# A change to a kernel

A Trainium2 kernel in raw Bass. Each change is traced through the code before it is run; then its result is given, and at the end why.

## The inputs

From the reference program:

~~~python
D_MODEL = 2048
BATCH = 1
SEQ = 256
DEPTH = 1
CHUNK = 64
Q_BLOCK = 128
ROPE_THETA = 10000.0
EPS = 1e-6
MIX_WIDTH = D_MODEL
HEAD_DIM = 128
A_WIDTH = MIX_WIDTH // 2
B_WIDTH = MIX_WIDTH - A_WIDTH
A_HEADS = A_WIDTH // HEAD_DIM
B_HEADS = B_WIDTH // HEAD_DIM
IDX_HEADS = 16
IDX_DIM = 64
TOPK_MAX = 256
SPLITS = (A_WIDTH, A_WIDTH, A_WIDTH, A_WIDTH, IDX_HEADS * IDX_DIM, IDX_DIM, IDX_HEADS,
          B_WIDTH, B_WIDTH, B_WIDTH, B_WIDTH)
N_IN = sum(SPLITS)
DEPTH_2 = 2
N_A = DEPTH_2 // 2
N_B = DEPTH_2 - N_A
POOL_WINDOWS = (2, 4, 8, 16)
N_POOL_GROUPS = len(POOL_WINDOWS)
POOL_GROUP = D_MODEL // N_POOL_GROUPS
N_DIFF_HEADS = D_MODEL // 256
DIFF_HEAD_DIM = D_MODEL // N_DIFF_HEADS // 2
V_HEAD_DIM = 2 * DIFF_HEAD_DIM
ROT_DIM = DIFF_HEAD_DIM // 4
ROPE_THETA_2 = 500000.0
D_FF = -(-8 * D_MODEL // (3 * 256)) * 256
_drawn_inputs = setup_inputs
def setup_inputs(seed=0):
    out = dict(first_inputs(seed))
    for name, value in second_inputs(seed + 1).items():
        if name != "x":
            out[name + "_2"] = value
    return out
def setup_inputs(seed=0):
    import zlib
    import numpy as np
    out = dict(_drawn_inputs(seed))
    spreads = {}
    factors = {'norm_g': 6.629,
     'q_norm_g': 8.0,
     'k_norm_g': 8.0,
     'idx_k_norm_g': 8.0,
     'hgrn_lb_logits': 8.0,
     'hgrn_norm_g': 27.035,
     'lambda_k1_2': 200.0,
     'lambda_k2_2': 200.0,
     'norm_mix_pre_2': 8.0,
     'norm_mix_post_2': 8.0,
     'norm_ffn_pre_2': 6.196,
     'norm_ffn_post_2': 8.0,
     'pool_scale_2': 6.328,
     'kv_norm_2': 8.0,
     'subln_gain_2': 38.973,
     'lambda_q1_2': 8.0}
    for name, (base, spread) in spreads.items():
        noise = np.random.default_rng([zlib.crc32(name.encode()), seed]).standard_normal(out[name].shape)
        drawn = base * np.exp(spread * noise) if base else spread * noise
        out[name] = jnp.asarray(drawn.astype(out[name].dtype))
    for name, factor in factors.items():
        out[name] = (out[name] * factor).astype(out[name].dtype)
    return out
~~~

## The kernel

This version passes the check below. Parts that the changes do not touch are left out, as marked.

~~~python
import numpy as np
import concourse.bass as bass
from concourse import mybir
F32 = mybir.dt.float32
F32R = mybir.dt.float32r
I32 = mybir.dt.int32
ALU = mybir.AluOpType
ACT = mybir.ActivationFunctionType
AX = mybir.AxisListType
P = 128
D = 2048
KT = D // P
T = 256
TT = T // P
HALF = 512
# ... lines 16 to 23 left out
FF = 5632
FT = FF // P
FG = FF // HALF
# ... lines 27 to 34 left out
RING = 5
SEVEN = ((3, 6, 9, 12, 15), (3, 6, 9, 12, 15))
HI_SLOTS = 4
SLAB = 2048
# ... lines 39 to 78 left out
def build(nc, t_in, out):
# ... lines 80 to 85 left out
    raw = at("raw", [P, RING, SLAB], RAW0)
# ... lines 87 to 98 left out
    CHAINED = 2
    gu_side = [at(f"gu_side{i}", [P, 2, 4, P], kb) for i, kb in enumerate((G0 + 40, G0 + 36))]
    gu_side_r = [at(f"gu_side_r{i}", [P, 2, 4, P], kb, F32R) for i, kb in enumerate((G0 + 40, G0 + 36))]
    tsum = at("tsum", [P, 2, 4, HALF], X0)
# ... lines 103 to 111 left out
    I_Q, A_Q, A_K, A_V, A_G, R_F, R_Q, R_I, R_G = 0, 1, 2, 3, 4, 5, 6, 0, 8
# ... lines 113 to 237 left out
    S = Stage
    st_q1 = S("quarter1", 4, 2, 2, 2, HALF, 2, wide(w_in, FIRST), h)
    st_q2 = S("quarter2", 4, 2, 2, 2, HALF, 2, wide(w_in, FIRST, 2), h, k0=KT // 4)
    st_first = S("first", 2, 4, 2, 2, HALF, 2, wide(w_in, FIRST[4:]), h)
# ... lines 242 to 246 left out
    st_gu = [S(f"gu{l}", FG, 8, 2, 2, HALF, 2, ffn_src(l), h, gain=(N_FFN0, N_FFN1)[l]) for l in range(2)]
# ... lines 248 to 255 left out
    for st in (st_rest, st_out, st_pool, st_gu[0], st_down[0], st_k, st_q, st_v, st_o, st_gu[1], st_down[1]):
        for g in range(st.groups):
            paired = st in st_gu and g >= CHAINED
# ... lines 259 to 264 left out
    number = {(st.name, g, s): m for m, (st, g, s) in enumerate(slabs)}
    N_SLABS = len(slabs)
    N_FRONT = number["out", 0, 0]
    def is_part(m):
        return slabs[m][2] in ("A", "B", "C", "D")
# ... lines 270 to 274 left out
        st, g, s = slabs[m]
        return st_down.index(st) if st in st_down and s in SEVEN[g] else None
# ... lines 277 to 280 left out
    def sums_before(m):
        return sum(2 * is_sums(i) + 4 * (slabs[i][2] == "A") for i in range(m))
    def gu_no(l, g):
        return (FG - CHAINED) * l + g - CHAINED
# ... lines 285 to 290 left out
    for m, (st, g, s) in enumerate(slabs):
        if s == "A":
# ... lines 293 to 299 left out
    for j, (st, g, s) in enumerate(RAWS):
        landings[j % RING] += 0 if isinstance(s, str) else 32
        LANDED.append(landings[j % RING])
    PARTS = {"A": (("raw", 0), ("sum", 1)), "B": (("sum", 0), ("raw", 2)), "C": (("sum", 2), ("raw", 3)), "D": (("sum", 3),)}
    def pair_order(st, g):
        return (0, 1) if place(st, g, 0) < place(st, g, 1) else (1, 0)
    def raw_pair(of, st, g, q):
        a, b = sorted(place(st, g, i) for i in range(2))
        return of[:, a:b + 1:b - a, q * HALF:(q + 1) * HALF]
    def part_source(of_raw, of_sum, st, g, kind, q):
        return raw_pair(of_raw, st, g, q) if kind == "raw" else of_sum[:, :, q, :]
    MIX_DONE = max(SEVEN[0]) + 1
    def gu_loaded(l, g, b):
        return 8 + l * (FG - CHAINED + 2) + max(g - CHAINED + 1, 0) if b else 8 + 2 * l
    def down_loaded(l, g, b):
        return gu_loaded(l, FG - 1, b) + g + 1
# ... lines 316 to 328 left out
        st, g, s = slabs[m]
# ... lines 330 to 332 left out
    def ada_slot(a):
        if a < 4:
            return raw[:, 1 + a]
# ... lines 336 to 358 left out
    for st, g, s in slabs:
        if (s in (0, "A") or st is st_pool) and st is not st_small:
# ... lines 361 to 407 left out
    sums_made, side_made, side_hi_made, acc_paused = (
        sem(n) for n in ("sums_made", "side_made", "side_hi_made", "acc_paused"))
# ... lines 410 to 432 left out
    turn_no = {"quarter1": 0, "quarter2": 0, "first": 0, "second": 0, "small": 0, "rest": 0, "out": 1, "pool": 2, "gu0": 3, "k": 4, "q": 4, "v": 4,
# ... lines 434 to 471 left out
        if (st.name, g, b) in done_no:
# ... lines 473 to 477 left out
    LOADED = {}
# ... lines 479 to 482 left out
    def bank(st, g, b):
        return (wk if st in st_gu and g % 2 else acc)[:, b, :]
# ... lines 485 to 498 left out
    def _(sp):
# ... lines 500 to 520 left out
        def fetch_x(l):
            sp.wait_ge(slab_used, number[st_gu[l].name, FG - 1, "D"] + 1)
            for t in range(TT):
                sp.dma_start(x[:, t], x_kept[:, t]).then_inc(x_fetched, 16)
        for m, (st, g, s) in enumerate(RAWS):
            if st in st_gu:
                l = st_gu.index(st)
# ... lines 528 to 553 left out
            for part in range(2):
                src, (a, b), how = st.src(g, s, part)
                if how is None:
                    dst = raw[:, r, a:b]
                elif how == "part":
                    dst = raw[:, r, :].rearrange("p (k h n) -> p k h n", k=2, h=2)[:, :, part, :]
                else:
                    dst = raw[:, r, a:b].rearrange("p (k n) -> p k n", n=how)
# ... lines 562 to 569 left out
    def _(pe):
        def product(st, g, s, tokens=range(TT), between=None):
# ... lines 572 to 574 left out
            if st.lhs is gt:
                pe.wait_ge(g_ready, 2 * FG * (st is st_down[1]) + s + 1)
# ... lines 577 to 587 left out
            for t in tokens:
# ... lines 589 to 594 left out
                for n in ([s] if st is st_pool else range(st.halves)):
# ... lines 596 to 603 left out
                    for kk in range(st.kt):
# ... lines 605 to 608 left out
                        if st is st_pool:
                            k, first, last, a = (2 * g + s) * 4 + kk, kk == 0, kk == 3, kk * HALF
                        else:
                            k, a = st.k(s, kk), (kk * st.halves + n) * st.width
                            first, last = s == 0 and kk == 0, s == st.slabs - 1 and kk == st.kt - 1
                            first = first and (st.name, g, b) not in LOADED
# ... lines 615 to 618 left out
                        pe.matmul(o, l_hi, w_hi[:, c], start=first, stop=False, skip_group_check=loaded)
# ... lines 620 to 647 left out
        def first_products(st, turn, banks_read=None, between=None):
# ... lines 649 to 662 left out
        def turns(turn, first, last):
            def fill():
                for i in range(first, last):
                    turn(i)
            return fill
        def in_pairs(turn, first, last):
            left = list(range(first, last))
# ... lines 670 to 673 left out
        def skewed_end(st, g, between, ahead=2):
# ... lines 675 to 679 left out
        def skewed_start(st, turn, turned=2):
# ... lines 681 to 986 left out
        def seven(l, g, s):
# ... lines 988 to 991 left out
            def add(o, lhs, slab, q, first=False, last=False):
                c = slice(q * HALF, (q + 1) * HALF)
                w_hi, w_lo = hi[:, slab % HI_SLOTS, c], lo[:, place(*slabs[slab]), c]
                pe.matmul(o, lhs[0], w_hi, start=first, stop=False)
                pe.matmul(o, lhs[0], w_lo, start=False, stop=False)
                return pe.matmul(o, lhs[1], w_hi, start=False, stop=last)
            first, last = s == min(SEVEN[g]), s == max(SEVEN[g])
            pe.wait_ge(slab_split, m + 1)
            pe.wait_ge(g_ready, 2 * FG * (l + 1) if first else 2 * FG * l + s + 1)
            add(wk[:, 0, :], gt(k0, 0), m, 0, first, last)
# ... lines 1002 to 1004 left out
            add(wk[:, 3, :], s3, m, 1, first, last).then_inc(slab_used, 1)
            pe.wait_ge(slab_split, m + 2)
            add(wk[:, 1, :], s1, m + 1, 0, first, last)
            add(wk[:, 2, :], s2, m + 1, 1, first, last)
            add(acc[:, 2, :], gt(k1, 1), m + 1, 2).then_inc(slab_used, 1)
        def gu_part(l, g, s, t, n):
            st = st_gu[l]
            m, b = number[st.name, g, s], st.bank(t, n)
            o = bank(st, g, b)
            for kk in range(st.kt):
# ... lines 1015 to 1018 left out
                pe.matmul(o, l_hi, w_hi, start=False, stop=False, skip_group_check=g >= CHAINED)
                pe.matmul(o, l_hi, w_lo, start=False, stop=False, skip_group_check=g >= CHAINED)
                mm = pe.matmul(o, l_lo, w_hi, start=False, stop=last, skip_group_check=g >= CHAINED)
# ... lines 1022 to 1025 left out
        def gu_product(l, g, s):
            pe.wait_ge(slab_split, number[st_gu[l].name, g, s] + 1)
# ... lines 1028 to 1032 left out
        def gu_pair(l, g):
            st, i = st_gu[l], gu_no(l, g)
# ... lines 1035 to 1042 left out
            def add(o, lhs, part, block, first=False, read=False):
                kind, q = PARTS[part][block]
                out = []
                for p in range(2):
                    c = (2 * block + at_i[p]) * HALF
                    w_hi = hi[:, m[part] % HI_SLOTS, c:c + HALF]
                    w_lo = lo[:, place(st, g, p), q * HALF:(q + 1) * HALF] if kind == "raw" else tsum_lo[:, at_i[p], q, :]
                    pe.matmul(o, lhs[p][0], w_hi, start=first and p == 0, stop=False, skip_group_check=True)
# ... lines 1051 to 1055 left out
            pe.wait_ge(slab_split, m["A"] + 1)
            pe.wait_ge(side_made, GU_SIDES[l] + 6)
            pe.wait_ge(acc_free[0], use[st.name, g, 0] - 1)
            add(x0, tiles(0, 0), "A", 0, True, True)[1].then_inc(chain_made, 1)
# ... lines 1060 to 1062 left out
            add(x2, sides(1), "A", 1, read=True)[1].then_inc(chain_made, 1)
# ... lines 1064 to 1066 left out
            first, second = add(x3, sides(0), "B", 0, True, True)
            first.then_inc(slab_used, 1)
            second.then_inc(chain_made, 1)
            add(x0, tiles(1, 0), "B", 1)[1].then_inc(slab_used, 1)
            pe.wait_ge(slab_split, m["C"] + 1)
            pe.wait_ge(chain_copied, 2 * i + 1)
            add(x2, sides(2), "C", 0, read=True)[1].then_inc(chain_made, 1)
            pe.wait_ge(acc_loaded[1], gu_loaded(l, g, 1))
            add(x1, sides(3), "C", 1)[1].then_inc(slab_used, 1)
            pe.wait_ge(slab_split, m["D"] + 1)
            pe.wait_ge(chain_copied, 2 * i + 2)
            add(x2, tiles(1, 1), "D", 0)[1].then_inc(slab_used, 1)
# ... lines 1079 to 1083 left out
        def ffn(l):
            st = st_gu[l]
            def turn_last_gated():
                for t in range(TT):
                    pe.wait_ge(*free_at(st, FG - 1, t, 1))
# ... lines 1089 to 1098 left out
            for g in range(1, CHAINED):
                for s in range(st.slabs - (g == CHAINED - 1)):
                    product(st, g, s)
            for g in range(CHAINED, FG):
                gu_pair(l, g)
                for s in range(2, st.slabs - (g < FG - 1)):
# ... lines 1105 to 1129 left out
                ins.then_inc(d_scored, 1)
        def d_turns(hd):
            pe.wait_ge(d_combined, 2 * hd + 2)
            if hd >= 2:
                pe.wait_ge(d_wT, hd - 1)
            for c, (t, kb) in enumerate(HEAD_BLOCKS):
                ins = pe.transpose(wk[:, 2 + hd % 2, c * P:(c + 1) * P],
                                   w2[:, (2 * hd + t) % 4, kb * P:(kb + 1) * P], ident[:])
            ins.then_inc(d_wturned, 1)
        def d_values(hd):
            if hd == 0:
                pe.wait_ge(d_masked, TT * DIFF_H)
            if hd in (2, 3):
                pe.wait_ge(d_wT, DIFF_H - 3 + hd)
            if hd >= 4:
                pe.wait_ge(h_ready, h_done(5) + hd - 3)
            if hd == 4:
                for t in range(TT):
                    for n in range(2):
                        pe.wait_ge(*free_at(st_v, 1, t, n))
            for c, (t, kb) in enumerate(HEAD_BLOCKS):
                ins = pe.matmul(wk[:, hd % 4, t * VD:(t + 1) * VD], w2T[:, hd, c, :],
                                kv[:, 2 + hd // 4, kb, (hd % 4) * VD:(hd % 4 + 1) * VD], start=kb == 0, stop=kb == t)
            ins.then_inc(d_summed, 1)
        def o_ready(t, q):
            pe.wait_ge(d_normed, 16 if q // 2 else 8)
        turn = turner(5, lambda k, t: o2[:, t, k * P:(k + 1) * P], o_ready)
        for n in range(Q_STEPS):
            product(st_q, n // 8, n % 8)
        for n in range(V_STEPS):
            product(st_v, n // 8, n % 8, range(TT), in_pairs(turn, 0, 4) if n == V_STEPS - 1 else None)
            if SCORES <= n < SCORES + DIFF_H:
                d_scores(n - SCORES)
            if TURNS <= n < TURNS + DIFF_H:
                d_turns(n - TURNS)
            for hd in D_VALUES_AT.get(n, ()):
                d_values(hd)
        product(st_o, 0, 0)
        for hd in range(4, DIFF_H):
            d_values(hd)
        product(st_o, 0, 1)
        product(st_o, 0, 2)
        product(st_o, 0, 3, range(TT), in_pairs(turn, 4, 8))
        for s in range(4, st_o.slabs):
            product(st_o, 0, s)
        for s in range(st_o.slabs - 2):
            product(st_o, 1, s)
        skewed_end(st_o, 1, turns(x_turner(6, 2), 0, 2))
        ffn(1)
        skewed_end(st_down[1], 1, None, 4)
    @block.scalar
    def _(act):
        made = [0]
        def conv(m):
            if is_part(m):
                conv_part(m)
                return
            st = slabs[m][0]
            r = place(*slabs[m])
            if is_sums(m):
                act.wait_ge(sums_made, sums_before(m) + 2)
            else:
                act.wait_ge(raw_landed[r], LANDED[raw_no[slabs[m][0].name, slabs[m][1], slabs[m][2]]])
            if followed_by_sums(m):
                act.wait_ge(sums_made, sums_before(m) + 1)
            if m >= HI_SLOTS:
                act.wait_ge(slab_used, m - HI_SLOTS + 1)
            n = 2 if st.gain is None else st.kt
            w = cols_of(m) // n
            for kk in range(n):
                c, k = slice(kk * w, (kk + 1) * w), gain_k(m, kk)
                scale = 1.0 if gain_of(m) is None else gcols[:, st.gain, k:k + 1]
                ins = act.activation(hi[:, m % HI_SLOTS, c], raw[:, r, c], ACT.Copy, scale=scale)
                if kk % (n // 2) == n // 2 - 1:
                    ins.then_inc(hi_made, 1)
        def conv_part(m):
            st, g, part = slabs[m]
            first = number[st.name, g, "A"]
            act.wait_ge(slab_used, m - HI_SLOTS + 1)
            if part == "A":
                for i in range(2):
                    act.wait_ge(raw_landed[place(st, g, i)], LANDED[raw_no[st.name, g, i]])
            if part == "C":
                act.wait_ge(sums_made, sums_before(first) + 3)
            if part == "D":
                act.wait_ge(sums_made, sums_before(first) + 4)
            for block, (kind, q) in enumerate(PARTS[part]):
                if (part, block) == ("A", 1):
                    act.wait_ge(sums_made, sums_before(first) + 2)
                dst = hi[:, m % HI_SLOTS, block * GW:(block + 1) * GW].rearrange("p (i n) -> p i n", i=2)
                act.activation(dst, part_source(raw, tsum, st, g, kind, q), ACT.Copy
                               ).then_inc(hi_made, 2 if part == "D" else 1)
        def conv_to(m):
            while made[0] <= min(m, N_SLABS - 1):
                if sevens(made[0]) is not None and slabs[made[0]][1] == 0:
                    side_hi(sevens(made[0]), SEVEN[0].index(slabs[made[0]][2]))
                conv(made[0])
                st, g, s = slabs[made[0]]
                if st in st_gu and g == CHAINED - 1 and s in (5, 6, 7):
                    l = st_gu.index(st)
                    if s > 5:
                        side_hi_pair(l, s - 6)
                    if s < 7:
                        tile_hi_pair(l, s - 5)
                made[0] += 1
        def tile_hi_pair(l, p):
            act.wait_ge(side_made, GU_SIDES[l] + 2 * p + 1)
            act.activation(h_parts[:, :, 0, 2 * p:2 * p + 2, :].rearrange("p t k c -> p k t c"),
                           gu_side[p][:, 0].rearrange("p (k t) c -> p k t c", k=2), ACT.Copy).then_inc(side_hi_made, 1)
        def side_hi_pair(l, p):
            act.wait_ge(side_made, GU_SIDES[l] + 3 * p + 2)
            act.activation(gu_side_r[p][:, 0].rearrange("p j c -> p (j c)"), gu_side[p][:, 1].rearrange("p j c -> p (j c)"), ACT.Copy
                           ).then_inc(side_hi_made, 1)
        def chain_start(l, g):
            st = st_gu[l]
            act.wait_ge(chain_made, 4 * gu_no(l, g) + 1)
            act.activation(bank(st, g, 2), bank(st, g, 0), ACT.Copy).then_inc(acc_loaded[2], 1)
        def chain_copy(l, g, i):
            act.wait_ge(chain_made, 4 * gu_no(l, g) + (2, 4)[i])
            act.activation(part_sums[:, i, :], bank(st_gu[l], g, 2), ACT.Copy).then_inc(chain_copied, 1)
        def side_hi(l, i):
            act.wait_ge(side_made, DOWN_SIDES[l] + 2 * i + 1)
            act.activation(side_r[i][:, 0].rearrange("p j c -> p (j c)"), side[i][:, 1].rearrange("p j c -> p (j c)"), ACT.Copy
                           ).then_inc(side_hi_made, 1)
        def run(st, evac, post=None):
            for g in range(st.groups):
                end = number[st.name, g, st.slabs - 1]
                conv_to(end + 2)
                evac(g)
                if post:
                    conv_to(end + 4)
                    post(g)
        def split(j, first, last):
            for i in range(first, last):
                t, q = FILLS_OF[j][i]
                act.wait_ge(turned, 8 * j + i + 1)
                dst = ho_hi if j == 5 and q < 2 else h_hi
                act.activation(dst[:, t, 4 * q:4 * q + 4, :], wk[:, i % 4, :].rearrange("p (k c) -> p k c", k=4), ACT.Copy
                               ).then_inc(h_hi_made, 1)
        def split_first(j, st):
            split(j, 0, 4)
            conv_to(number[st.name, 0, 2])
            split(j, 4, 6)
            conv_to(number[st.name, 0, 3])
            split(j, 6, 8)
        def split_modulated(i):
            act.wait_ge(xn_parked, i + 1)
            act.wait_ge(mod_ready, (1, 2, 3, 4, 5, 5, 5, 5)[i])
            if i >= 2:
                act.wait_ge(h_ready, 2 * (i - 1))
            for k in (2 * i, 2 * i + 1):
                src = xnT[:, :, k, :]
                act.activation(h_raw[:, k % 4].rearrange("p (t c) -> p t c", t=TT), src, ACT.Identity,
                               bias=sh[:, k:k + 1], scale=gs[:, k:k + 1])
                act.activation(h_hi[:, :, k, :], src, ACT.Identity,
                               bias=sh[:, k:k + 1], scale=gs[:, k:k + 1]).then_inc(h_hi_made, 1)
        def squares(j):
            for t in range(TT):
                act.wait_ge(x_ready, 2 * (j - 2) + t + 1)
                act.activation(xn[:, t], x[:, t], ACT.Square, accum_out=stats[:, t:t + 1]).then_inc(x_squares, 1)
        for i, (name, l) in enumerate((("norm_g", 0), ("norm_mix_pre_2", 0), ("norm_ffn_pre_2", 0), ("kv_norm_2", None),
                                       ("norm_mix_pre_2", 1), ("norm_ffn_pre_2", 1))):
            v = t_in[name] if l is None else t_in[name][l]
            act.dma_start(rows[i * KT:(i + 1) * KT, :], v.rearrange("(k p) -> k p", p=P)).then_inc(gains_in, 16)
        act.dma_start(rows[6 * KT:8 * KT, :], t_in["ada_b"][0, 0:2 * D].rearrange("(k p) -> k p", p=P)
                      ).then_inc(gains_in, 16)
        for t in range(TT):
            act.dma_start(x[:, t], t_in["x"][0, t * P:(t + 1) * P, :]).then_inc(x_in, 16)
# ... lines 1298 to 1319 left out
        def seg_evac(st, g, seg, func=ACT.Copy):
# ... lines 1321 to 1325 left out
        def hand_over(st, g, after, tokens=range(TT)):
# ... lines 1327 to 1379 left out
        def head_sums(seg, t):
            first = 16 * (seg == A_K) + 8 * t
            seg_wait(act, st_second, 1 + (seg == A_K))
            if first:
                act.wait_ge(head_squares, first)
            for hd in range(HEADS):
                act.activation(sq_out[:, hd * HD:(hd + 1) * HD], proj[:, seg, t, hd * HD:(hd + 1) * HD], ACT.Square,
                               accum_out=head_sq[:, first + hd:first + hd + 1]).then_inc(head_squares, 1)
# ... lines 1388 to 1584 left out
        def ffn(l):
            st = st_gu[l]
            def evac(g):
                paired = CHAINED <= g + 1 < FG
                if paired:
                    conv_to(number[st.name, g + 1, "C"])
                    chain_start(l, g + 1)
                if g:
                    act.wait_ge(g_blocks, (FG - 1) * l + g)
# ... lines 1594 to 1601 left out
            def post(g):
                if g == FG - 2:
                    act.wait_ge(slab_used, number[st.name, FG - 1, "C"] + 1)
                if g < FG - 1:
                    act.wait_ge(g_blocks, (FG - 1) * l + g + 1)
                for i in range(2):
                    k = slice(4 * g + 2 * i, 4 * g + 2 * i + 2)
                    if g == FG - 1:
# ... lines 1610 to 1617 left out
            for g in range(FG):
# ... lines 1619 to 1621 left out
                conv_to(end + ((9 if g + 1 >= CHAINED else 6) if g < FG - 1 else 4))
# ... lines 1623 to 1628 left out
        def k_evac(g, st=st_k, g0=0):
# ... lines 1630 to 1681 left out
        conv_to(number["o", 0, 4])
        split(5, 4, 8)
        skewed_turn(m_evac(st_o, 2), 6, st_gu[1])
        square = ffn(1)
        for t in range(TT):
            for n in range(2):
                square(1, t, n)
    @block.vector
    def _(vec):
        steps = [0]
        made, ada_next = [0], [0]
        def step(ins):
            steps[0] += 1
            ins.then_inc(vec_step, 1)
            vec.wait_ge(vec_step, steps[0])
        def ada(a):
            ada_wait(vec, a)
            if a in (N_MOD, N_MOD + 8):
                vec.wait_ge(gate_b_in, 16 * (a // 8 - 3))
            for kk in range(2):
                k = 2 * (a % 8) + kk
                src, dst = ada_slot(a)[:, kk * GW:(kk + 1) * GW], ada_sum[a // 8]
                if k == 0 and a < N_MOD:
                    ins = vec.tensor_scalar(dst[:], src, c_col[:, k:k + 1], None, ALU.mult)
                else:
                    vec.wait_ge(ada_added, added(a) + kk)
                    ins = vec.scalar_tensor_tensor(out=dst[:], in0=src, scalar=c_col[:, k:k + 1], in1=dst[:],
                                                   op0=ALU.mult, op1=ALU.add)
                ins.then_inc(ada_added, 1)
        def ada_to(a):
            while ada_next[0] < a:
                if ada_next[0] not in PE_ADA:
                    ada(ada_next[0])
                ada_next[0] += 1
        def conv(m):
            if is_part(m):
                conv_part(m)
                return
            st = slabs[m][0]
            r = place(*slabs[m])
            n = 2 if st.gain is None else st.kt
            w = cols_of(m) // n
            if followed_by_sums(m):
                vec.wait_ge(sums_made, sums_before(m) + 2)
            for kk in range(n):
                c, k = slice(kk * w, (kk + 1) * w), gain_k(m, kk)
                vec.wait_ge(hi_made, 2 * m + 2 * kk // n + 1)
                if gain_of(m) is None:
                    ins = vec.tensor_tensor(lo[:, r, c], raw[:, r, c], hi[:, m % HI_SLOTS, c], ALU.subtract)
                else:
                    ins = vec.scalar_tensor_tensor(out=lo[:, r, c], in0=raw[:, r, c], scalar=gcols[:, st.gain, k:k + 1],
                                                   in1=hi[:, m % HI_SLOTS, c], op0=ALU.mult, op1=ALU.subtract)
            ins.then_inc(slab_split, 1)
        def conv_part(m):
            st, g, part = slabs[m]
            for block, (kind, q) in enumerate(PARTS[part]):
                vec.wait_ge(hi_made, 2 * m + block + 1)
                w_hi = hi[:, m % HI_SLOTS, block * GW:(block + 1) * GW].rearrange("p (i n) -> p i n", i=2)
                ins = vec.tensor_tensor(part_source(lo, tsum_lo, st, g, kind, q), part_source(raw, tsum, st, g, kind, q), w_hi,
                                        ALU.subtract)
            ins.then_inc(slab_split, 1)
        def conv_to(m):
            while made[0] <= min(m, N_SLABS - 1):
                ada_to(ada_until(made[0]))
                before(made[0])
                conv(made[0])
                if sevens(made[0]) is not None and slabs[made[0]][1] == 0:
                    side_lo(sevens(made[0]), SEVEN[0].index(slabs[made[0]][2]))
                made[0] += 1
        def before(m):
            st, g, s = slabs[m]
            if st in st_gu:
                l = st_gu.index(st)
                if g == CHAINED - 1 and s in (6, 7):
                    tile_lo_pair(l, s - 6)
                if g == CHAINED - 1 and s in (5, 6):
                    side_sums_pair(l, s - 5)
                if g == CHAINED - 1 and s == 7:
                    side_lo_pair(l, 0)
                if g == CHAINED and s == "A":
# ... lines 1762 to 1767 stand in the diff
                    side_sums(l, SEVEN[0].index(s))
                if s in SEVEN[g]:
                    weight_sums(m)
                if s == MIX_DONE + 2:
                    mix_products(l, g)
                if s == MIX_DONE + 3:
                    mix_into_acc(l, g)
        def weight_sums(m):
            r = place(*slabs[m])
            b11, b12, b21, b22 = (raw[:, r, q * HALF:(q + 1) * HALF] for q in range(4))
            t1, t2, t4 = (raw[:, place(*slabs[m + 1]), q * HALF:(q + 1) * HALF] for q in range(3))
            j = raw_no[slabs[m][0].name, slabs[m][1], slabs[m][2]]
            vec.wait_ge(raw_landed[r], LANDED[j])
            vec.wait_ge(slab_used, LAST_USE[j + 1 - RING] + 1)
            step(vec.tensor_tensor(t1, b11, b12, ALU.add))
            vec.tensor_tensor(b12, b12, b22, ALU.add).then_inc(sums_made, 1)
            step(vec.tensor_tensor(t2, t1, b22, ALU.add))
            vec.tensor_tensor(t4, t2, b21, ALU.add).then_inc(sums_made, 1)
# ... lines 1786 to 1793 stand in the diff
            else:
                vec.wait_ge(slab_used, number[st.name, g - 1, "D"] + 1)
# ... lines 1796 to 1807 stand in the diff
            a = gu_side[p][:, 0].rearrange("p (k t) c -> p k t c", k=2)
            hi4, lo4 = (part[:, :, 2 * p:2 * p + 2, :].rearrange("p t k c -> p k t c") for part in (h_hi, h_lo))
            vec.wait_ge(slab_used, number[st_gu[l].name, CHAINED - 1, p] + 1)
            step(vec.tensor_tensor(a, hi4, lo4, ALU.add))
            for k in range(2):
                ins = vec.tensor_scalar(a[:, k], a[:, k], gcols[:, st_gu[l].gain, 2 * p + k:2 * p + k + 1], None, ALU.mult)
            step(ins)
            step(vec.tensor_tensor(s1, a21, a22, ALU.subtract))
            step(vec.tensor_tensor(s2, s1, a11, ALU.subtract))
            vec.tensor_tensor(s3, a11, a21, ALU.subtract)
            vec.tensor_tensor(s4, a12, s2, ALU.add).then_inc(side_made, 1)
        def tile_lo_pair(l, p):
            a = gu_side[p][:, 0].rearrange("p (k t) c -> p k t c", k=2)
            hi4, lo4 = (part[:, :, 2 * p:2 * p + 2, :].rearrange("p t k c -> p k t c") for part in (h_hi, h_lo))
            vec.wait_ge(side_hi_made, GU_HIS[l] + 2 * p + 1)
            vec.tensor_tensor(lo4, a, hi4, ALU.subtract).then_inc(side_made, 1)
        def side_lo_pair(l, p):
            vec.wait_ge(side_hi_made, GU_HIS[l] + 2 * p + 2)
            vec.tensor_tensor(gu_side_r[p][:, 1], gu_side[p][:, 1], gu_side_r[p][:, 0], ALU.subtract).then_inc(side_made, 1)
        def chain_end(l, g, i):
            st = st_gu[l]
            b = 3 if i else 1
            vec.wait_ge(chain_copied, 2 * gu_no(l, g) + i + 1)
            if i == 0:
                vec.wait_ge(chain_made, 4 * gu_no(l, g) + 3)
            vec.tensor_tensor(bank(st, g, b), bank(st, g, 3), part_sums[:, i, :], ALU.subtract).then_inc(acc_loaded[b], 1)
        def side_sums(l, i):
            s, gu = SEVEN[0][i], st_gu[l]
            a11, a21, a12, a22 = (side[i][:, 0, j, :] for j in range(4))
            s1, s2, s3, s4 = (side[i][:, 1, j, :] for j in range(4))
            flat = "p k t -> p (k t)"
            vec.wait_ge(slab_used, number[gu.name, FG - 1, 7] + 1)
            vec.wait_ge(g_turned, 2 * l + 2)
            step(vec.tensor_tensor(side[i][:, 0].rearrange("p j c -> p (j c)"), g_hi[:, 2 * s:2 * s + 2, :].rearrange(flat),
                                   g_lo[:, 2 * s:2 * s + 2, :].rearrange(flat), ALU.add))
            step(vec.tensor_tensor(s1, a21, a22, ALU.subtract))
            step(vec.tensor_tensor(s2, s1, a11, ALU.subtract))
            vec.tensor_tensor(s3, a11, a21, ALU.subtract)
            vec.tensor_tensor(s4, a12, s2, ALU.add).then_inc(side_made, 1)
        def side_lo(l, i):
            vec.wait_ge(side_hi_made, DOWN_HIS[l] + i + 1)
            vec.tensor_tensor(side_r[i][:, 1], side[i][:, 1], side_r[i][:, 0], ALU.subtract).then_inc(side_made, 1)
        def mix_products(l, g):
            b = mixed[g]
            vec.wait_ge(slab_used, number[st_down[l].name, g, f"sums{max(SEVEN[g])}"] + 1)
            step(vec.tensor_copy(b[0][:], wk[:, 0, :]))
            step(vec.tensor_tensor(b[1][:], wk[:, 2, :], b[0][:], ALU.add))
            step(vec.tensor_tensor(b[2][:], wk[:, 1, :], b[1][:], ALU.subtract))
            step(vec.tensor_tensor(b[3][:], wk[:, 3, :], b[1][:], ALU.add))
            step(vec.tensor_tensor(b[1][:], wk[:, 1, :], b[3][:], ALU.subtract))
        def mix_into_acc(l, g):
            b = mixed[g]
            vec.wait_ge(slab_used, number[st_down[l].name, g, MIX_DONE] + 1)
            for n, o in ((2, b[3]), (3, b[1])):
                vec.tensor_tensor(acc[:, n, :], acc[:, n, :], o[:], ALU.add).then_inc(acc_loaded[n], 1)
            vec.wait_ge(acc_paused, 2 * l + g + 1)
            for n, o in ((0, b[0]), (1, b[2])):
                vec.tensor_tensor(acc[:, n, :], acc[:, n, :], o[:], ALU.add).then_inc(acc_loaded[n], 1)
        def run(st, evac, post=None):
            for g in range(st.groups):
                end = number[st.name, g, st.slabs - 1]
                conv_to(end + 2)
                evac(g)
                if post:
                    conv_to(end + 4)
                    post(g)
        def rsqrt(y, ss, n, t1, t2):
            step(vec.tensor_scalar(t1, ss, 1.0 / n, EPS, ALU.mult, ALU.add))
            step(vec.tensor_scalar(y.bitcast(I32), t1.bitcast(I32), -0.5, float(0x5F3759DF), ALU.mult, ALU.add))
            for _ in range(3):
                step(vec.tensor_tensor(t2, y, y, ALU.mult))
                step(vec.scalar_tensor_tensor(out=t2, in0=t2, scalar=-0.5, in1=t1, op0=ALU.mult, op1=ALU.mult))
                step(vec.scalar_tensor_tensor(out=y, in0=t2, scalar=1.5, in1=y, op0=ALU.add, op1=ALU.mult))
        def rsqrt_col(y, ss, s, u):
            step(vec.tensor_scalar(s, ss, -0.5 / D, -0.5 * EPS, ALU.mult, ALU.add))
            step(vec.tensor_scalar(y.bitcast(I32), s.bitcast(I32), -0.5, float(0x5F3759DF - 2 ** 30 - 2 ** 22), ALU.mult, ALU.add))
            for _ in range(3):
                step(vec.scalar_tensor_tensor(out=u, in0=y, scalar=s, in1=y, op0=ALU.mult, op1=ALU.mult))
                step(vec.scalar_tensor_tensor(out=y, in0=u, scalar=1.5, in1=y, op0=ALU.add, op1=ALU.mult))
        def split(j, first, last):
            for i in range(first, last):
# ... lines 1889 to 1894 left out
        def split_first(j, st, between=None):
# ... lines 1896 to 1949 left out
        def tables():
# ... lines 1951 to 1961 left out
            A = [ang[:, i, :] for i in range(4)]
            step(vec.tensor_scalar(A[3], A[2], 1.0 / TWO_PI, MAGIC, ALU.mult, ALU.add))
            step(vec.tensor_scalar(A[3], A[3], MAGIC, None, ALU.subtract))
            for c in (C1, C2, C3):
                step(vec.scalar_tensor_tensor(out=A[2], in0=A[3], scalar=-c, in1=A[2], op0=ALU.mult, op1=ALU.add))
            PI = float(np.nextafter(np.float32(np.pi), np.float32(0)))
            step(vec.tensor_scalar(A[0], A[2], PI, -PI, ALU.min, ALU.max))
            step(vec.tensor_scalar(A[3], A[0], -1.0, None, ALU.mult))
            step(vec.tensor_tensor(A[3], A[3], A[0], ALU.max))
            vec.tensor_scalar(A[1], A[3], -1.0, float(np.pi / 2), ALU.mult, ALU.add).then_inc(angles_ready, 1)
# ... lines 1972 to 2004 left out
        def top_rounds(t, first, last):
            nk = (t + 1) * P
            if first == 0:
                vec.wait_ge(i_summed, 16 * (t + 1))
                step(vec.memset(score[0:64, t, t * P + 64:nk], NOT_ADMISSIBLE))
            for _ in range(first, last):
# ... lines 2011 to 2046 left out
        def r_scan(first, last):
            for hd in range(first, last):
# ... lines 2049 to 2281 left out
        x_evac(1, 0, 1)
        x_root(0)
        x_evac(1, 1, 0)
        split(2, 0, 1)
        x_evac(1, 1, 1)
        split(2, 1, 2)
        x_root(1)
        conv_to(number["pool", 1, 0])
        split(2, 2, 3)
        pool_evac(0)
        split(2, 3, 4)
        pool_evac(1)
        conv_to(number["pool", 1, 1])
        split(2, 4, 5)
        pool_evac(2)
        split(2, 5, 6)
        conv_to(number["gu0", 0, 0])
        pool_evac(3)
        split(2, 6, 7)
        pool_evac(4)
        m_scale(0, 0)
        vec.wait_ge(m_gained, 2)
        add_normed(m_gg, 0, 0)
        split(2, 7, 8)
        pool_evac(5)
        vec.wait_ge(m_gained, 5)
        add_normed(m_gg, 0, 1)
        split(3, 0, 2)
        pool_evac(6)
        conv_to(number["gu0", 0, 1])
        pool_evac(7)
        conv_to(number["gu0", 0, 2])
        m_scale(0, 1)
        vec.wait_ge(m_gained, 6)
        add_normed(m_gg, 1, 0)
        split(3, 2, 6)
        vec.wait_ge(m_gained, 8)
        add_normed(m_gg, 1, 1)
        conv_to(number["gu0", 0, 3])
        split(3, 6, 7)
        conv_to(number["gu0", 0, 4])
        split(3, 7, 8)
        conv_to(number["gu0", 0, 5])
        def m_evac(st, buf, gain, gain_in, norm_no):
            def evac(g, t, n):
                b = st.bank(t, n)
                c = slice((2 * g + n) * HALF, (2 * g + n + 1) * HALF)
                vec.wait_ge(m_squares, 8 * norm_no + 4 * g + 2 * t + n + 1)
                vec.wait_ge(*gain_in)
                vec.tensor_tensor(buf[:, t, c], acc[:, b, :], gain[:, c], ALU.mult).then_inc(acc_free[b], 1)
            conv_to(number[st.name, 0, st.slabs - 1] + 2)
            for t in range(TT):
                for n in range(2):
                    evac(0, t, n)
            conv_to(number[st.name, 1, st.slabs - 1] + 2)
            return evac
        def skewed_turn(evac, buf, i, j, st):
            evac(1, 0, 0)
            m_scale(i, 0)
            add_normed(buf, 0, 0)
            evac(1, 0, 1)
            vec.wait_ge(acc_free[1], free_at(st, 0, 0, 1)[1] - 1)
            add_normed(buf, 0, 1)
            split(j, 0, 2)
            evac(1, 1, 0)
            m_scale(i, 1)
            conv_to(number[st.name, 0, 2])
            add_normed(buf, 1, 0)
            evac(1, 1, 1)
            vec.wait_ge(acc_free[3], free_at(st, 0, 1, 1)[1] - 1)
            split(j, 2, 6)
            add_normed(buf, 1, 1)
            conv_to(number[st.name, 0, 3])
            split(j, 6, 7)
            conv_to(number[st.name, 0, 4])
            split(j, 7, 8)
            conv_to(number[st.name, 0, 5])
        def ffn(l):
            st = st_gu[l]
            def evac(g):
# ... lines 2362 to 2367 stand in the diff
                                             in1=gated[:, t, :], op0=ALU.mult, op1=ALU.mult).then_inc(acc_free[st.bank(t, 1)], 1)
            def turn_blocks(g, f):
                rows, k = slice(32 * f, 32 * f + 32), slice(4 * g, 4 * g + 4)
                for q in range(4):
                    toks = slice(32 * q, 32 * q + 32)
                    src = gated[toks].rearrange("p t (c f) -> p t c f", c=4)[:, :, :, rows]
                    dst = g_raw[rows, k, :].rearrange("p c (t j) -> p t c j", t=TT)[:, :, :, toks]
                    ins = vec.transpose(dst, src)
                if f == 3:
                    ins.then_inc(g_blocks, 1)
            def post(g):
                for i in range(2):
                    vec.wait_ge(g_hi_made, 2 * FG * l + 2 * g + i + 1)
                    k = slice(4 * g + 2 * i, 4 * g + 2 * i + 2)
                    src = wk[:, i, :] if g == FG - 1 else g_raw[:, k, :].rearrange("p k t -> p (k t)")
                    vec.tensor_tensor(g_lo[:, k, :].rearrange("p k t -> p (k t)"), src,
                                      g_hi[:, k, :].rearrange("p k t -> p (k t)"), ALU.subtract).then_inc(g_ready, 1)
            row_scale(2 + 2 * l)
            for g in range(FG):
                end = number[st.name, g, st.slabs - 1]
                conv_to(end + 2)
                evac(g)
                if g < FG - 1:
                    vec.wait_ge(acc_free[st.bank(TT - 1, 1)], free_at(st, g, TT - 1, 1)[1])
                    if g + 1 >= CHAINED:
                        chain_end(l, g + 1, 0)
                        conv_to(end + 5)
                        chain_end(l, g + 1, 1)
                    for f in range(4):
                        turn_blocks(g, f)
                        conv_to(end + (6 if g + 1 >= CHAINED else 3) + f)
                else:
                    conv_to(end + 4)
                post(g)
            vec.wait_ge(x_fetched, 16 * TT * (l + 1))
            return m_evac(st_down[l], m_a, gain_a, (post_in, 16 * (l + 1)), 1 + 2 * l)
        skewed_turn(ffn(0), m_a, 1, 4, st_k)
        row_scale(3)
        def k_evac(g, st=st_k, g0=0):
            for t in range(TT):
                b = st.bank(t, 1)
                bank_wait(vec, st, g, t, 1)
                vec.tensor_scalar(kv[:, g0 + g, t, HALF:GW], acc[:, b, :], rstd[:, t:t + 1], None, ALU.mult
                                  ).then_inc(acc_free[b], 1)
        run(st_k, k_evac)
        def q_evac(g):
            for t in range(TT):
                b = st_q.bank(t, 1)
                bank_wait(vec, st_q, g, t, 1)
                vec.tensor_scalar(q2[:, t, g * GW + HALF:(g + 1) * GW], acc[:, b, :], rstd[:, t:t + 1], None,
                                  ALU.mult).then_inc(acc_free[b], 1)
        def d_mask(hd):
            for t in range(TT):
                j, nk = 2 * hd + t, (t + 1) * P
                vec.wait_ge(d_scored, j + 1)
                if hd >= 2:
                    vec.wait_ge(d_combined, j - 3)
                vec.scalar_tensor_tensor(out=s2[:, j % 4, :, 0:nk],
                                         in0=wk[:, t, :].rearrange("p (e k) -> p e k", e=2)[:, :, 0:nk],
                                         scalar=HD ** -0.5,
                                         in1=causal[:, T - nk:T].unsqueeze(1).to_broadcast([P, 2, nk]),
                                         op0=ALU.mult, op1=ALU.add).then_inc(d_masked, 1)
                vec.wait_ge(d_masked, j + 1)
                vec.tensor_reduce(nmax[:, 2 * j:2 * j + 2], s2[:, j % 4, :, 0:nk], AX.X, ALU.max, negate=True
                                  ).then_inc(d_max, 1)
        def d_combine(hd):
            r = rsum[:, 4 * hd:4 * hd + 4]
            vec.wait_ge(d_exp, 4 * (hd + 1))
            step(vec.reciprocal(r, esum[:, 4 * hd:4 * hd + 4]))
            if hd >= 2:
                vec.wait_ge(d_wturned, hd - 1)
            for t in range(TT):
                j, nk = 2 * hd + t, (t + 1) * P
                r0, r1 = (rsum[:, 2 * j + e:2 * j + e + 1] for e in range(2))
                vec.tensor_tensor(r1, r1, nlam, ALU.mult)
                step(vec.tensor_scalar(w2[:, j % 4, 0:nk], s2[:, j % 4, 0, 0:nk], r0, None, ALU.mult))
                vec.scalar_tensor_tensor(out=w2[:, j % 4, 0:nk], in0=s2[:, j % 4, 1, 0:nk], scalar=r1,
                                         in1=w2[:, j % 4, 0:nk], op0=ALU.mult, op1=ALU.add).then_inc(d_combined, 1)
        def d_turn_blocks(src_of, dst, g, f):
            rows = slice(32 * f, 32 * f + 32)
# ... lines 2448 to 2509 left out
        skewed_turn(m_evac(st_o, m_g, gain_g, (mix1_in, 16), 2), m_g, 2, 6, st_gu[1])
# ... lines 2511 to 2549 left out
        for i, before in enumerate((N_MOD - 3, N_MOD - 2, N_MOD - 1, N_MOD + 1, N_MOD, N_MOD + 2, N_MOD + 5, N_MOD + 6)):
# ... lines 2551 to 2581 left out
        for buf, st in ((kv, st_k), (q2, st_q)):
# ... lines 2583 to 2620 left out
~~~

## The check

Each version is built for the chip and then run in the instruction-level simulator with its race detector on. The run must end, and the outputs must be finite and agree with the reference within bounds. A version can fail by a data race, a semaphore race, a deadlock, NaN or inf, wrong values, a read of memory that it has not written, or a refusal by the build. The simulator fills memory that was never written with NaN and refuses most reads of bytes that still belong to an earlier tile.

## Change 1, to the kernel above

~~~diff
--- before.py
+++ after.py
@@ -1762,6 +1762,8 @@
                     side_lo_pair(l, 1)
                 if s == "A":
                     pair_sums(l, g)
+                if s == "C":
+                    third_sum(l, g)
             if st in st_down:
                 l = st_down.index(st)
                 if g == 0 and s in SEVEN[0]:
@@ -1786,8 +1788,8 @@
         def pair_sums(l, g):
             st = st_gu[l]
             done = sums_before(number[st.name, g, "A"])
-            b11, b12, b21, b22 = (raw_pair(raw, st, g, q) for q in range(4))
-            t1, t2, t3, t4 = (tsum[:, :, q, :] for q in range(4))
+            b11, b12, b22 = (raw_pair(raw, st, g, q) for q in (0, 1, 3))
+            t1, t2 = tsum[:, :, 0, :], tsum[:, :, 1, :]
             if g == CHAINED:
                 vec.wait_ge(stored, 16 * TT * (l + 1))
                 vec.wait_ge(x_squares, 8 + 4 * l)
@@ -1796,12 +1798,17 @@
             for i in range(2):
                 vec.wait_ge(raw_landed[place(st, g, i)], LANDED[raw_no[st.name, g, i]])
             vec.tensor_tensor(t1, b12, b11, ALU.add).then_inc(sums_made, 1)
-            vec.tensor_tensor(t3, b22, b12, ALU.add)
             vec.wait_ge(sums_made, done + 1)
-            vec.tensor_tensor(t2, t1, b22, ALU.add).then_inc(sums_made, 2)
-            vec.wait_ge(sums_made, done + 3)
-            vec.tensor_tensor(t4, t2, b21, ALU.add).then_inc(sums_made, 1)
-            vec.wait_ge(sums_made, done + 4)
+            vec.tensor_tensor(t2, t1, b22, ALU.add).then_inc(sums_made, 1)
+            vec.wait_ge(sums_made, done + 2)
+        def third_sum(l, g):
+            st = st_gu[l]
+            vec.tensor_tensor(tsum[:, :, 2, :], raw_pair(raw, st, g, 3), raw_pair(raw, st, g, 1), ALU.add).then_inc(sums_made, 1)
+            vec.wait_ge(sums_made, sums_before(number[st.name, g, "A"]) + 3)
+        def fourth_sum(l, g):
+            st = st_gu[l]
+            vec.tensor_tensor(tsum[:, :, 3, :], tsum[:, :, 1, :], raw_pair(raw, st, g, 2), ALU.add).then_inc(sums_made, 1)
+            vec.wait_ge(sums_made, sums_before(number[st.name, g, "A"]) + 4)
         def side_sums_pair(l, p):
             a11, a21, a12, a22 = (gu_side[p][:, 0, j, :] for j in range(4))
             s1, s2, s3, s4 = (gu_side[p][:, 1, j, :] for j in range(4))
@@ -2362,6 +2369,8 @@
                 if CHAINED <= g + 1 < FG:
                     conv_to(number[st.name, g + 1, "C"])
                 for t in range(TT):
+                    if t and CHAINED <= g + 1 < FG:
+                        fourth_sum(l, g + 1)
                     vec.wait_ge(*free_at(st, g, t, 0))
                     bank_wait(vec, st, g, t, 1)
                     vec.scalar_tensor_tensor(out=gated[:, t, :], in0=bank(st, g, st.bank(t, 1)), scalar=rstd[:, t:t + 1],
~~~

### Trace

1. Hunks in order.
   - `before`: slab "C" of a paired group now calls `third_sum`.
   - `pair_sums`: keeps t1 (raw q0, q1) and t2 (t1, raw q3). Its increments on `sums_made` become 1 and 1, and its last wait is done+2 instead of done+4.
   - `third_sum`: tsum q2 = raw q3 + raw q1, one increment, wait done+3.
   - `fourth_sum`: tsum q3 = tsum q1 + raw q2, one increment, wait done+4.
   - `ffn` `evac`: calls `fourth_sum(l, g + 1)` at t = 1.

2. Semaphore totals. `sums_before` counts 4 per "A" slab, and the new increments are 1+1+1+1 = 4.
   - The scalar queue waits +2 before ("A", 1), which reads sum 1 = t2. t2 now brings exactly +2.
   - "C" waits +3 for sum 2 = t3, and `third_sum` brings +3.
   - "D" waits +4 for sum 3 = t4, and `fourth_sum` brings +4.
   - "B" reads sum 0 = t1, covered by the earlier wait of "A".
   - All increments come from the vector queue, each followed by a wait on its own value, so no two increments compete for one level.

3. Coverage. `fourth_sum` runs for g with 2 <= g+1 < 11, so g = 1..9 and groups 2..10. `pair_sums` and `third_sum` run once for each of the same groups when "A" and "C" are converted. First trip g = 1: with A, B, C, D directly after end, `conv_to(end + 2)` converts A and B, `evac` converts C, `fourth_sum` runs at t = 1, and D is converted in `conv_to(end + 5)`. The previous trip's furthest conversion is end+9 of a ten-slab group, or end+6 for g = 0, so D never comes early. Last trip g = 9 makes the sum of group 10, and g = 10 makes none.

4. Could it deadlock? `third_sum` needs nothing from the scalar queue beyond conv B, and scalar conv C comes after its conv B. For D, the scalar `evac` converts only to "C" before its printed chain step. Vector conv D came after the whole of `evac(g)` already, so TensorE could not have needed D before group g's banks were drained. Lines inside the scalar `evac` are left out, but the printed ones show no cycle.

5. What do the operands of `third_sum` hold? It reads raw q1 and q3. Conversions so far are A (raw 0, sum 1) and B (sum 0, raw 2). Neither touches q1 or q3, and ("raw", 3) is converted in C, after the sum. Nothing stale here, whatever memory `lo` occupies.

6. What do the operands of `fourth_sum` hold? It reads tsum q1 and raw q2 after conv A, B and C. Conv A wrote `tsum_lo` at q1, and conv B wrote `lo` at q2, through `part_source(lo, tsum_lo, ...)`. Before the change, `vec.wait_ge(sums_made, done + 4)` finished t4 ahead of all these writes. The question is whether `lo` lies over `raw` and `tsum_lo` over `tsum`. Their definitions are in left-out lines, so the printed uses must answer.

7. Evidence for `lo` over `raw`.
   - `lo` is indexed with the same ring slot, `lo[:, r, c]`, r = `place(...)`.
   - Vector `conv` of a slab followed by sums waits `sums_made` +2, the completion of t4 = t2 + b21. Conversion itself needs only the changed b12 (+1, all that the scalar queue awaits). The extra level makes sense if writing `lo` destroys b21.
   - `weight_sums` waits `slab_used`, a TensorE count, before writing sums into a raw slot. Of the down slabs' weights TensorE reads only `hi` and `lo`, so that wait guards the raw slot because `lo` is in it.

8. Evidence for `tsum_lo` over `tsum`. The house pattern is printed for `gu_side` and `gu_side_r`: same addresses G0+40 and G0+36, with the residual written in place by `side_lo_pair`. `tsum` sits at X0, and `fetch_x` waits for "D" of the last group to be used by TensorE before it refills x, which fits residuals living there too. Old `pair_sums` also kept vector from conv A until t4 was done. Sharing is the consistent reading.

9. Result of sharing, first trip (group 2). After conv A, tsum q1 holds t2 - hi(t2); after conv B, raw q2 holds b21 - hi(b21). `fourth_sum` therefore adds two residuals instead of t2 + b21. Scalar conv D rounds that tiny value to `hi`, vector takes its remainder, and TensorE multiplies `tiles(1, 1)` by nearly zero. `add(x2, tiles(1, 1), "D", 0)` loses an entire term of the seven-product scheme in every paired group of both layers. The numbers stay finite.

10. Is there a race ahead of the wrong values? Conv A and conv B write the bytes that `fourth_sum` reads, on one queue. The Trainium skill's VectorE page says its drain does not make a same-engine read-after-write safe. `third_sum`, issued after both conversions, is waited on at done+3. The original code let t2's increment stand for the earlier unmarked t3, so a later VectorE completion covers earlier ones. The conversions are ordered before `fourth_sum`.

11. Could SP reload the raw pair while `fourth_sum` reads q2? The last part using raw is C. Its `slab_used` increment is on `add(x1, sides(3), "C", 1)`, behind `acc_loaded[1]` at `gu_loaded(l, g, 1)`, one level per paired group. That level comes from `chain_end(l, g + 1, 0)`, issued after `evac(g)` and hence after `fourth_sum`. A reload released by C is ordered; the exact reload wait is left out.

12. The write of tsum q3, after the first paired group: its previous reader is the previous group's D, covered by `vec.wait_ge(slab_used, number[st.name, g - 1, "D"] + 1)` in `pair_sums`. Operands are SBUF float32, two inputs over all 128 partitions, legal on VectorE. No new buffer is added.

13. Weighing. Counts, order and hang checks close on printed lines. The fault is `fourth_sum` reading tsum q1 and raw q2 after their residuals replaced them, on every schedule, in every paired group. It rests on the inferred sharing of `lo`/`raw` or `tsum_lo`/`tsum`; either alone spoils the sum. The forecast is finite but wrong values.

Verdict before the run: it gives wrong values (chance of passing: 9 in 100).

### Result

The version read memory that it had not written, or went out of bounds.

~~~text
RuntimeError: Attempt to read data for sbuf tensor tsum_71 (id: 28) accessed memory that's potentially conflicting with
  - tsum_lo_72 (line 83, 
~~~

## Trying a fix

Steps 6 to 9 found this fault. The message's tsum (id 28) is the first operand of `fourth_sum`, and tsum_lo is the alias that slab "A" wrote at q1. Its line 83 belongs to the conflicting entry, where the text is cut. Raw q2 is likely lost likewise.

~~~diff
--- before.py
+++ after.py
@@ -1211,5 +1211,5 @@
                     act.wait_ge(raw_landed[place(st, g, i)], LANDED[raw_no[st.name, g, i]])
             if part == "C":
-                act.wait_ge(sums_made, sums_before(first) + 3)
+                act.wait_ge(sums_made, sums_before(first) + 4)
             if part == "D":
                 act.wait_ge(sums_made, sums_before(first) + 4)
@@ -1763,4 +1763,5 @@
                 if s == "A":
                     pair_sums(l, g)
+                    fourth_sum(l, g)
                 if s == "C":
                     third_sum(l, g)
@@ -1805,9 +1806,9 @@
             st = st_gu[l]
             vec.tensor_tensor(tsum[:, :, 2, :], raw_pair(raw, st, g, 3), raw_pair(raw, st, g, 1), ALU.add).then_inc(sums_made, 1)
-            vec.wait_ge(sums_made, sums_before(number[st.name, g, "A"]) + 3)
+            vec.wait_ge(sums_made, sums_before(number[st.name, g, "A"]) + 4)
         def fourth_sum(l, g):
             st = st_gu[l]
             vec.tensor_tensor(tsum[:, :, 3, :], tsum[:, :, 1, :], raw_pair(raw, st, g, 2), ALU.add).then_inc(sums_made, 1)
-            vec.wait_ge(sums_made, sums_before(number[st.name, g, "A"]) + 4)
+            vec.wait_ge(sums_made, sums_before(number[st.name, g, "A"]) + 3)
         def side_sums_pair(l, p):
             a11, a21, a12, a22 = (gu_side[p][:, 0, j, :] for j in range(4))
@@ -2370,6 +2371,4 @@
                     conv_to(number[st.name, g + 1, "C"])
                 for t in range(TT):
-                    if t and CHAINED <= g + 1 < FG:
-                        fourth_sum(l, g + 1)
                     vec.wait_ge(*free_at(st, g, t, 0))
                     bank_wait(vec, st, g, t, 1)
~~~

The fourth sum now reads q1 of `tsum` and raw q2 before slab "A" is converted, and is waited on at done+3. The third sum stays at "C" and brings done+4, which the scalar queue now awaits there. The total stays 4. The new risk is the swapped counts: "C" at the old level would read an unmade q2. No cycle arises, since `third_sum` needs only the conversion of "B". A left-out reader of `sums_made` is the remaining doubt. Chance of passing: 90 in 100.

The patched version passed the check.

The pass confirms that the run completes within bounds once `fourth_sum` reads its operands before slab "A" is converted; the patched version was not run on a chip. It cures the fault and keeps the third sum at "C", but gives up the late fourth sum. That raw q2 is lost too rests on left-out lines. The scalar wait for +4 at "D" is now redundant, and the call could equally stand at the end of `pair_sums`.

## Why change 1 failed

The rule that decides the case is in the check's own statement: most reads of bytes that still belong to an earlier tile are refused. It is applied at the read, so the run stops before any value is compared. Before the change, `vec.wait_ge(sums_made, done + 4)` in `pair_sums` finished t4 ahead of conv A.

A chip has no such check, but with shared bytes `fourth_sum` would add a residual in place of t2, so D's term would be wrong there too (not run).

The trace in hindsight. Steps 6 to 9 reached the cause. The message confirms the sharing of `tsum` and `tsum_lo` that step 8 inferred; that of `lo` and `raw` in step 7 remains an inference, and the failure does not need it.

The wrong steps are 9, with "The numbers stay finite", and 13, with "The forecast is finite but wrong values." They assumed that the simulator would carry the residual through to the comparison. The check as printed says it "refuses most reads of bytes that still belong to an earlier tile". Conv A wrote the bytes last, under the separate name `tsum_lo`, so a read through `tsum` meets that refusal first.

The trace named no fault outside the operands of `fourth_sum`, and the pass of the patched version shows none in what it keeps of the change. Its counts hold: four increments for each paired group, `fourth_sum` for groups 2 to 10.

To carry over. When a change moves a read later, past an in-place conversion that writes the same bytes under another tensor name, check which name wrote them last. In this check most such reads are refused before wrong values can be compared.
